# A change to a kernel

A Trainium2 kernel in Tile for eight cores. Each change is traced through the code before it is run; then its result is given, and at the end why.

## The inputs

From the reference program:

~~~python
D_MODEL = 1024
BATCH = 1
SEQ = 256
DEPTH = 2
ATT_GROUPS = ((128, 1), (512, 4), (2048, 16))
HEADS_PER_GROUP = 4
N_ATT_HEADS = HEADS_PER_GROUP * len(ATT_GROUPS)
ATT_HEAD_DIM = 64
ATT_WIDTH = N_ATT_HEADS * ATT_HEAD_DIM
ATT_OUT_WIDTH = HEADS_PER_GROUP * ATT_HEAD_DIM
BLOCK = 128
ALIBI_MAX = 8.0
NEG_INF = -1e30
RET_HEADS = 8
RET_KEY_DIM = 64
RET_VAL_DIM = 128
RET_QK_WIDTH = RET_HEADS * RET_KEY_DIM
RET_V_WIDTH = RET_HEADS * RET_VAL_DIM
RET_CHUNK = 128
ROPE_BASE = 10000.0
D_FF = 2816
N_EXPERTS = 8
TOP_K = 2
EPS = 1e-6
IN_SIZES = (ATT_WIDTH, ATT_WIDTH, ATT_WIDTH, RET_QK_WIDTH, RET_QK_WIDTH, RET_V_WIDTH, RET_V_WIDTH, D_MODEL, D_MODEL)
IN_COLS = sum(IN_SIZES)
IN_SPLIT_POINTS = tuple(int(v) for v in np.cumsum(IN_SIZES)[:-1])
kernel_name = 'hybrid_dilated_retention_moe_block'
_drawn_inputs = setup_float32
def setup_float32(seed: int = 0) -> dict:
    key = jax.random.key(0)
    ks = jax.random.split(key, 24)
    n_dense = (DEPTH + 1) // 2
    n_moe = DEPTH // 2
    f32 = jnp.float32
    def w(k, shape, fan_in):
        return jax.random.normal(k, shape, f32) * (fan_in ** -0.5)
    def gain(k, shape):
        return 1.0 + 0.05 * jax.random.normal(k, shape, f32)
    def bias(k, shape, scale):
        return scale * jax.random.normal(k, shape, f32)
    D = D_MODEL
    return {
        'x': jax.random.normal(ks[0], (BATCH, SEQ, D), f32),
        'c': jax.random.normal(ks[1], (BATCH, D), f32),
        'w_ada': w(ks[2], (DEPTH, D, 6 * D), D),
        'b_ada': bias(ks[3], (DEPTH, 6 * D), 0.02),
        'norm_pre_mix': gain(ks[4], (DEPTH, D)),
        'w_in': w(ks[5], (DEPTH, D, IN_COLS), D),
        'w_att_proj': w(ks[6], (DEPTH, ATT_OUT_WIDTH, D), ATT_OUT_WIDTH),
        'w_ret_proj': w(ks[7], (DEPTH, RET_V_WIDTH, D), RET_V_WIDTH),
        'w_mix_out': w(ks[8], (DEPTH, D, D), D),
        'norm_post_mix': gain(ks[9], (DEPTH, D)),
        'norm_pre_ffn': gain(ks[10], (DEPTH, D)),
        'w_ffn_gate': w(ks[11], (n_dense, D, D_FF), D),
        'w_ffn_up': w(ks[12], (n_dense, D, D_FF), D),
        'w_ffn_down': w(ks[13], (n_dense, D_FF, D), D_FF),
        'w_router': w(ks[14], (n_moe, D, N_EXPERTS), D),
        'b_router': bias(ks[15], (n_moe, N_EXPERTS), 0.01),
        'w_exp_gate': w(ks[16], (n_moe, N_EXPERTS, D, D_FF), D),
        'w_exp_up': w(ks[17], (n_moe, N_EXPERTS, D, D_FF), D),
        'w_exp_down': w(ks[18], (n_moe, N_EXPERTS, D_FF, D), D_FF),
        'norm_post_ffn': gain(ks[19], (DEPTH, D)),
    }
def setup_float32(seed=0):
    import zlib
    import numpy as np
    out = dict(_drawn_inputs(seed))
    spreads = {}
    factors = {'b_router': 8.0}
    for name, (base, spread) in spreads.items():
        noise = np.random.default_rng([zlib.crc32(name.encode()), seed]).standard_normal(out[name].shape)
        drawn = base * np.exp(spread * noise) if base else spread * noise
        out[name] = __import__('jax').numpy.asarray(drawn.astype(out[name].dtype))
    for name, factor in factors.items():
        out[name] = (out[name] * factor).astype(out[name].dtype)
    return out
def setup_inputs():
    return {k: jnp.asarray(v).astype(jnp.bfloat16) for k, v in setup_float32(0).items()}
~~~

## The kernel

This version passes the check below. Parts that the changes do not touch are left out, as marked.

~~~python
import numpy as np
import concourse.bass as bass
from concourse import dve_ops, mybir
BF = mybir.dt.bfloat16
HF = mybir.dt.float16
I32 = mybir.dt.int32
U32 = mybir.dt.uint32
F32 = mybir.dt.float32
A = mybir.ActivationFunctionType
O = mybir.AluOpType
AX = mybir.AxisListType.X
MESH = ("core_a", "core_b", "hbm")
GROUPS = [list(range(8))]
P = 128
EPS = 1e-6
WINDOW = 4
def input_shard_spec():
    return {
        "x": (None, None, MESH),
        "c": (None, MESH),
        "w_ada": (None, MESH, None),
        "norm_pre_mix": (None, MESH),
# ... lines 23 to 43 left out
    lg = np.log1p(-np.exp2(-5.0 - np.arange(8)))
# ... lines 45 to 47 left out
    core = np.zeros((8, 128, 256 + 768 + 2), np.float64)
# ... lines 49 to 60 left out
def kernel(tc, ins, outs):
# ... lines 62 to 68 left out
    iota_d = nc.inline_tensor(np.tile(np.arange(512, dtype=np.float16), (128, 1)), name="iota_tab")
    pid = nc.sync.partition_id()
    with (
        tc.sbuf_pool(name="const", bufs=1) as cp,
        tc.sbuf_pool(name="wts", bufs=6) as wp,
        tc.sbuf_pool(name="gp", bufs=2) as gpp,
        tc.sbuf_pool(name="comm", bufs=1) as cm,
        tc.sbuf_pool(name="work", bufs=2) as wk,
        tc.psum_pool(name="ps", bufs=7) as pp,
        tc.psum_pool(name="pw", bufs=1) as pwp,
    ):
        def psum(shape, dt=F32, name="ps"):
            return pp.tile(shape, dt, name=name, tag="ps")
        issued = []
        paced = mybir.DependencyInfo(mybir.DependencyClass.Sync, mybir.DependencyReason.SCHED_ONLY)
        def dma(out, in_, window=WINDOW):
            i = nc.sync.dma_start(out=out, in_=in_)
            if len(issued) >= window:
                tc.add_manual_dep(i.ins, issued[-window].ins.name, paced, reason="bound the load queue")
            issued.append(i)
            return i
        adma = nc.scalar.dma_start
        c_bf = cp.tile([P, 1], BF, name="c_bf")
        dma(out=c_bf[:], in_=ins["c"][:, :].rearrange("a (p o) -> (a p) o", o=1))
        xn = cp.tile([P, 2, P], BF, name="xn")
        dma(out=xn[:], in_=ins["x"][0, :, :].rearrange("(t p) d -> p t d", p=P))
        ada0 = wp.tile([P, 6144], BF, name="ada0", tag="W")
        for a in (0, 1024):
            dma(out=ada0[:, a : a + 1024], in_=ins["w_ada"][0, :, a : a + 1024])
        sv = cp.tile([20, P], BF, name="sv")
        tc.keep_in_program_order(nc.scalar.preload_act_table_set("exp_and_others"))
        pida = nc.scalar.partition_id()
        idf = cp.tile([P, P], F32, name="idf")
        adma(out=idf[:], in_=id_d[:, :])
        adma(out=sv[0:12, :], in_=ins["b_ada"].rearrange("l (v s p) -> s (l v) p", v=6, s=8)[bass.ds(pida, 1), :, :].rearrange("s a p -> (s a) p"))
        adma(out=sv[12:14, :], in_=ins["norm_pre_mix"][:, :])
        cf = cp.tile([P, 4], F32, name="cf")
        tc.keep_in_program_order(nc.scalar.activation(cf[:, 0:1], c_bf[:], A.Tanh, scale=0.5))
        tc.keep_in_program_order(nc.scalar.preload_act_table_set("natural_log_exp_and_others"))
        for i, n in enumerate(("norm_pre_mix", "norm_post_mix", "norm_pre_ffn", "norm_post_ffn")):
            if i:
                nc.gpsimd.dma_start(out=sv[12 + 2 * i : 14 + 2 * i, :], in_=ins[n][:, :])
        iota = cp.tile([P, 512], HF, name="iota")
        rope = cp.tile([P, 2, 256], F32, name="rope")
        core = cp.tile([P, 1026], F32, name="core")
        def load_w_in(l):
            w = wp.tile([P, 8, 960], BF, name=f"w_in{l}", tag="W")
            gt = gpp.tile([P, 6144], BF, name=f"gp{l}", tag="gp")
            wg = gt[:, 0:2048].rearrange("p (k c) -> p k c", k=8)
            src = ins["w_in"][l].rearrange("(k p) c -> p k c", p=P)
            def ld(dst0, n, base, step):
                off = nc.sync.snap(base + step * pid) if step else base
                dma(out=w[:, :, dst0 : dst0 + n], in_=src[:, :, bass.ds(off, n)])
            def ldj(dst0, base):
                off = nc.sync.snap(base + 64 * (pid // 2))
                dma(out=w[:, :, dst0 : dst0 + 64], in_=src[:, :, bass.ds(off, 64)])
            def ldk(dst, n, base, step):
                off = nc.sync.snap(base + step * pid)
                for k in (0, 4):
                    dma(out=dst[:, k : k + 4, :], in_=src[:, k : k + 4, bass.ds(off, n)])
            ld(0, 64, 2304, 64)
            ld(64, 64, 2816, 64)
            if l == 0:
                dma(out=rope[:], in_=rope_d[:, :, :])
            ldk(w[:, :, 256:384], 128, 3328, 128)
            ldj(384, 1536)
            ldj(448, 1792)
            ldj(512, 2048)
            ldj(576, 0)
            ldj(640, 256)
            if l == 0:
                cdst = core_d.rearrange("a p c -> (a p) c")[bass.ds(nc.sync.snap(pid * 128), 128), :]
                dma(out=core[:, 0:256], in_=cdst[:, 0:256])
                dma(out=core[:, 1024:1026], in_=cdst[:, 1024:1026])
            ldj(704, 768)
            ldj(768, 1024)
            ldj(832, 512)
            ldj(896, 1280)
            if l == 0:
                dma(out=core[:, 256:640], in_=cdst[:, 256:640])
                dma(out=core[:, 640:1024], in_=cdst[:, 640:1024])
            ldk(w[:, :, 128:256], 128, 4352, 128)
            if l == 0:
                for a in range(2048, 6144, 1024):
                    dma(out=ada0[:, a : a + 1024], in_=ins["w_ada"][0, :, a : a + 1024])
            for dst0, base in ((128, 6400), (0, 5376)):
                ldk(wg[:, :, dst0 : dst0 + 128], 128, base, 128)
            return w, wg, gt
        def load_proj(l, gt):
            wa = gt[0:64, 2048:2560].rearrange("p (j c) -> p j c", j=4)
            wr = gt[:, 2560:3584].rearrange("p (k c) -> p k c", k=8)
            wm = gt[:, 3584:4736].rearrange("p (k c) -> p k c", k=8)
            dma(out=wa, in_=ins["w_att_proj"][l].rearrange("(j p) c -> p j c", p=64))
            for dst, n in ((wr, "w_ret_proj"), (wm, "w_mix_out")):
                for k in (0, 4):
                    dma(out=dst[:, k : k + 4, 0:P], in_=ins[n][l, k * P : (k + 4) * P, :].rearrange("(k p) c -> p k c", p=P))
            return wa, wr, wm
        def load_ffn(gate, up, down, name, w=None):
            window = WINDOW if w is None else 6
            if w is None:
                w = wp.tile([P, 8704], BF, name=name, tag="W")
            g = w[:, 0:2816].rearrange("p (k c) -> p k c", k=8)
            u = w[:, 2816:5632].rearrange("p (k c) -> p k c", k=8)
            d = w[:, 5632:8704].rearrange("p (k c) -> p k c", k=3)
            for dst, srcw in ((g, gate), (u, up)):
                for k0, k1 in ((0, 3), (3, 6), (6, 8)):
                    dma(out=dst[:, k0:k1, :], in_=srcw[k0 * P : k1 * P, :].rearrange("(k p) c -> p k c", p=P), window=window)
            for k in range(2):
                dma(out=d[:, k, :], in_=down[k * P : (k + 1) * P, :], window=window)
            dma(out=d[0:96, 2, :], in_=down[256:352, :], window=window)
            return g, u, d, w
        w_in = [load_w_in(0)]
        adma(out=iota[:], in_=iota_d[:, :])
        proj = [load_proj(0, w_in[0][2])]
        ffn0 = load_ffn(ins["w_ffn_gate"][0], ins["w_ffn_up"][0], ins["w_ffn_down"][0], "ffn0")
        ada1 = wp.tile([P, 6144], BF, name="ada1", tag="W")
        for a in range(0, 6144, 1024):
            dma(out=ada1[:, a : a + 1024], in_=ins["w_ada"][1, :, a : a + 1024])
        w_in.append(load_w_in(1))
        proj.append(load_proj(1, w_in[1][2]))
        wrt = cp.tile([P, 8], BF, name="wrt")
        dma(out=wrt[:], in_=ins["w_router"][0, :, :])
        br = cp.tile([1, 8], BF, name="br")
        dma(out=br[:], in_=ins["b_router"][:, :])
        tri = cp.tile([P, P], BF, name="tri")
        nc.gpsimd.dma_start(out=tri[:], in_=tri_d[:, :])
        experts = []
        for e in range(8):
            if e < 6:
                experts.append(load_ffn(ins["w_exp_gate"][0, e], ins["w_exp_up"][0, e], ins["w_exp_down"][0, e], f"exp{e}"))
        def late_expert(e):
            experts.append(load_ffn(ins["w_exp_gate"][0, e], ins["w_exp_up"][0, e], ins["w_exp_down"][0, e], f"exp{e}", experts[e - 6][3]))
        idb = cp.tile([P, P], BF, name="idb")
        nc.vector.tensor_copy(idb[:], idf[:])
        idh = cp.tile([P, P], HF, name="idh")
        nc.vector.tensor_copy(idh[:], idf[:])
        ones_m = cp.tile([P, P], BF, name="ones_m")
        nc.vector.memset(ones_m[:], 1.0)
        ones_v = cp.tile([P, P], BF, name="ones_v")
        nc.vector.memset(ones_v[:], 1.0 / 128)
        eps_t = cp.tile([P, 1], F32, name="eps_t")
        nc.vector.memset(eps_t[:], EPS)
        eps4_t = cp.tile([P, 1], F32, name="eps4_t")
        nc.vector.memset(eps4_t[:], 4 * EPS)
        hs = cm.tile([P, 8, 768], BF, name="hs")
        hsf = hs[:].rearrange("p a b -> p (a b)").bitcast(HF)
        big = hsf[:, 0:2048].rearrange("p (r c) -> p r c", r=8)
        retd = hsf[:, 2048:4096].rearrange("p (r c) -> p r c", r=8)
        mrgd = hsf[:, 4096:6144].rearrange("p (r c) -> p r c", r=8)
        hsf3 = hsf.rearrange("p (r c) -> p r c", r=8)
        red = cm.tile([P, 8, 512], BF, name="red")
        redd = red[:].rearrange("p a b -> p (a b)").bitcast(HF)[:, 0:2048].rearrange("p (r c) -> p r c", r=8)
        find = red[:].rearrange("p a b -> p (a b)")[:, 0:2048].rearrange("p (t r d) -> p t r d", t=2, r=8)
        sd = cm.tile([P, 8, 24], F32, name="sd")
        e1d = cm.tile([P, 8, 24], F32, name="e1d")
        attd = red[0:64].rearrange("p a b -> p (a b)").bitcast(HF)[:, 2048:3072].rearrange("p (r c) -> p r c", r=8)
        modA = cm.tile([P, 8, 2], F32, name="modA")
        modB = cm.tile([P, 8, 4], F32, name="modB")
        modC = cm.tile([P, 8, 6], F32, name="modC")
        shared = [t[:] for t in (hs, red, sd, e1d, modA, modB, modC)]
        with tc.collective(replica_groups=GROUPS, shared_outs=shared, sems=36) as cc:
            nsem = [0]
            def xchg(dst, src, **kw):
                s = cc.sems[nsem[0]]
                nsem[0] += 1
                inc = cc.remote_dma_broadcast_einops(dst, src, remote_sem=s, **kw)
                cc.wait_inc(s, inc, acquire=[dst])
            hot = pwp.tile([P, 512], F32, name="hot")
            def warm(n, after=None):
                for i in range(n):
                    src = iota[:]
                    if i == 0 and after is not None:
                        src = after
                    m = nc.tensor.matmul(hot[:, 0 : src.free_size()], idb[:], src, start=True, stop=True, skip_group_check=True)
                    tc.keep_in_program_order(m)
            def table(name):
                i = nc.scalar.preload_act_table_set(name)
                tc.keep_in_program_order(i)
            def act(o, i, f, **kw):
                nc.scalar.activation(o, i, f, **kw)
            nc.vector.tensor_scalar(cf[:, 1:2], cf[:, 0:1], 0.5, 0.5, O.mult, O.add)
            nc.vector.tensor_tensor(cf[:, 3:4], cf[:, 1:2], c_bf[:], O.mult)
            ca = cp.tile([P, 2], BF, name="ca")
            nc.vector.tensor_copy(ca[:, 0:1], cf[:, 3:4])
            nc.vector.tensor_tensor(ca[:, 1:2], cf[:, 3:4], ca[:, 0:1], O.subtract)
            svT = cp.tile([P, 20], F32, name="svT")
            def transpose_vectors():
                pst = psum([P, 20], BF)
                tc.keep_in_program_order(nc.tensor.transpose(pst[:], sv[:], idb[0:20, 0:20]))
                nc.vector.tensor_copy(svT[:], pst[:])
            x = cp.tile([P, 2, P], F32, name="xres")
            nc.vector.tensor_copy(x[:], xn[:])
            mod = cp.tile([P, 12], F32, name="mod")
            def mod_part(ada, l, v0, nv, dst, late=False):
                ps = psum([P, nv * 8, 2])
                for v in range(nv):
                    for s in range(8):
                        o = ((v0 + v) * 8 + s) * P
                        nc.tensor.matmul(ps[:, v * 8 + s, :], ada[:, o : o + P], ca[:], start=True, stop=True)
                src = wk.tile([P, 8, nv], F32, name=f"ms{l}{v0}", bufs=1)
                lo = wk.tile([P, nv * 8], F32, name=f"ml{l}{v0}", bufs=1)
                tc.keep_in_program_order(nc.vector.tensor_copy(lo[:], ps[:, :, 1]))
                nc.vector.tensor_tensor(
                    src[:].rearrange("p s v -> p v s"),
                    ps[:, :, 0].rearrange("p (v s) -> p v s", v=nv),
                    lo[:].rearrange("p (v s) -> p v s", v=nv), O.add)
                xchg(dst[:], src[:], rearrange="R p S v -> S p R v")
                if (l, v0) == (0, 0):
                    transpose_vectors()
                if late:
                    return
                mod_recv(l, v0, nv, dst)
            def mod_recv(l, v0, nv, dst):
                o = l * 6 + v0
                nc.vector.tensor_reduce(mod[:, o : o + nv], dst[:].rearrange("p r v -> p v r"), AX, O.add)
                nc.vector.tensor_tensor(mod[:, o : o + nv], mod[:, o : o + nv], svT[:, o : o + nv], O.add)
            scal = cp.tile([P, 8], F32, name="scal")
            def pre_gain(l, ffn):
                o = l * 6 + 3 * ffn
                d = scal[:, l * 4 + 2 * ffn : l * 4 + 2 * ffn + 1]
                g = svT[:, 12 + 4 * ffn + l : 13 + 4 * ffn + l]
                nc.vector.scalar_tensor_tensor(d, mod[:, o + 1 : o + 2], 1.0, g, O.add, O.mult)
            def post_gain(l, ffn):
                o = l * 6 + 3 * ffn
                d = scal[:, l * 4 + 2 * ffn + 1 : l * 4 + 2 * ffn + 2]
                g = svT[:, 14 + 4 * ffn + l : 15 + 4 * ffn + l]
                nc.vector.tensor_tensor(d, mod[:, o + 2 : o + 3], g, O.mult)
            def gather_sum(dst, n):
                nc.vector.tensor_reduce(dst, sd[:, :, 0:n].rearrange("p r c -> p c r"), AX, O.add)
            def rstd(dst, src, doubled=False):
                act(dst, src, A.Ln, bias=(eps4_t if doubled else eps_t)[:], scale=1.0 / 1024)
                act(dst, dst, A.Exp, scale=-0.5)
            def square_sum(dst, src):
                j = wk.tile([P, P], BF, name="jq", tag="h5", bufs=4)
                return nc.scalar.activation(j[:], src, A.Square, accum_out=dst)
            def residual_stats(nq=4):
                st = wk.tile([P, 2, nq], F32, name=f"st{nq}")
                for t in range(2):
                    tc.keep_in_program_order(square_sum(st[:, t, nq - 1 : nq], x[:, t, :]))
                return st
            sent = []
            def send_hidden(r, g2, sh, dummies=7):
                hn = wk.tile([P, 2, P], HF, name="hnn", tag="h5", bufs=4)
                xs = wk.tile([P, 256], HF, name="xs")
                nc.vector.tensor_scalar(hn[:, 0, :], x[:, 0, :], r[:, 0, :], None, O.mult)
                act(hn[:, 1, :], x[:, 1, :], A.Copy, scale=r[:, 1, :])
                tp = [psum([P, P], HF) for _ in range(2)]
                for t in range(2):
                    nc.tensor.transpose(tp[t][:], hn[:, t, :], idh[:])
                sent.append(nc.vector.tensor_scalar(xs[:, 0:P], tp[0][:], g2, sh, O.mult, O.add))
                act(xs[:, P:256], tp[1][:], A.Identity, scale=g2, bias=sh)
                xchg(big, xs[:], repeat="R p c -> S p R c")
                warm(dummies, xs[:])
                return big
            def first_norm():
                st = residual_stats(1)
                xchg(sd[:, :, 0:2], st[:].rearrange("p t c -> p (t c)"), repeat="R p c -> S p R c")
                r = wk.tile([P, 2, 1], F32, name="rxn", bufs=1)
                gather_sum(r[:].rearrange("p t c -> p (t c)"), 2)
                rstd(r[:], r[:])
                return send_hidden(r, scal[:, 0:1], mod[:, 0:1])
            def exchange_stats(yn, grow, st, doubled, dummies=12, waiting=None):
                nq = st.shape[2]
                gy = wk.tile([P, 2, P], F32, name="gy", tag="f", bufs=6)
                for t in range(2):
                    y = yn[t][:, 0:P]
                    nc.vector.tensor_tensor(gy[:, t, :], y, grow, O.mult)
                    square_sum(st[:, t, 0:1], y)
                    if t:
                        j = wk.tile([P, P], BF, name="j1", tag="h5", bufs=4)
                        nc.vector.scalar_tensor_tensor(j[:], gy[:, t, :], 1.0, gy[:, t, :], O.mult, O.mult, accum_out=st[:, t, 1:2])
                    else:
                        square_sum(st[:, t, 1:2], gy[:, t, :])
                    j = wk.tile([P, P], BF, name="j2", tag="h5", bufs=4)
                    nc.vector.scalar_tensor_tensor(j[:], gy[:, t, :], 2.0, x[:, t, :], O.mult, O.mult, accum_out=st[:, t, 2:3])
                    if nq > 4:
                        nc.vector.tensor_copy(st[:, t, 3:11], yn[t][:, P : P + 8])
                        nc.vector.tensor_tensor(st[:, t, 3:11], yn[t][:, P + 8 : P + 16], st[:, t, 3:11], O.add)
                n = 2 * nq
                xchg(sd[:, :, 0:n], st[:].rearrange("p t c -> p (t c)"), repeat="R p c -> S p R c")
                if waiting:
                    waiting()
                warm(dummies)
                s = wk.tile([P, 2, nq], F32, name=f"sum{nq}")
                gather_sum(s[:].rearrange("p t c -> p (t c)"), n)
                ry = wk.tile([P, 2, 1], F32, name="ryn", bufs=1)
                rx = wk.tile([P, 2, 1], F32, name="rxn", bufs=1)
                u = wk.tile([P, 2, 1], F32, name="un", bufs=1)
# ... lines 357 to 359 left out
                nc.vector.tensor_tensor(u[:], u[:], ry[:], O.mult)
                last = nc.vector.tensor_tensor(u[:], s[:, :, nq - 1 : nq], u[:], O.add)
                rstd(rx[:], u[:])
                with tc.issue_after(last.ins):
                    for t in range(2):
                        nc.vector.scalar_tensor_tensor(x[:, t, :], gy[:, t, :], ry[:, t, :], x[:, t, :], O.mult, O.add)
                return s, ry, rx, last
            def norm_pair(yn, grow, st, g2, sh, doubled=False, dummies=(12, 7), waiting=None):
                _, ry, rx, _ = exchange_stats(yn, grow, st, doubled, dummies[0], waiting)
                return send_hidden(rx, g2, sh, dummies[1])
            def half_tanh(src):
                t = wk.tile([P, 256], F32, name="ht", tag="f", bufs=6)
                act(t[:], src, A.Tanh, scale=0.5)
                return t
            def mixer(l, h, mid, ahead, idle, between):
                w, wg, _ = w_in[l]
                wa, wr, wm = proj[l]
                def projT(c0, w=w):
                    ps = psum([P, 256])
                    for k in range(8):
                        nc.tensor.matmul(ps[:], w[:, k, c0 : c0 + P], h[:, k, :], start=(k == 0), stop=(k == 7))
                    return ps
                qk = projT(0)
                sw = wk.tile([P, 256], F32, name="sw", tag="f", bufs=6)
                for b in range(4):
                    q = b ^ 1
                    nc.scalar.copy(sw[b * 32 : b * 32 + 32, :], qk[q * 32 : q * 32 + 32, :])
                rc = wk.tile([P, 256], F32, name="rc", tag="f", bufs=6)
                nc.vector.tensor_tensor(rc[:], qk[:], rope[:, 0, :], O.mult)
                nc.vector.tensor_tensor(sw[:], sw[:], rope[:, 1, :], O.mult)
                qT = wk.tile([64, 256], HF, name="qT", tag="hm", bufs=7)
                kT = wk.tile([64, 256], HF, name="kT", tag="hm", bufs=7)
                nc.vector.tensor_tensor(kT[:], rc[64:128, :], sw[64:128, :], O.add)
                nc.vector.tensor_tensor(qT[:], rc[0:64, :], sw[0:64, :], O.add)
                v = wk.tile([P, 2, 320], HF, name="v", tag="B15", bufs=5)
                for t in range(2):
                    vp = psum([P, 320])
                    for k in range(8):
                        nc.tensor.matmul(vp[:], h[:, k, t * P : (t + 1) * P], w[:, k, 256:576], start=(k == 0), stop=(k == 7))
                    nc.scalar.copy(v[:, t, :], vp[:])
                qa = projT(576)
                qA = wk.tile([P, P], HF, name="qA", bufs=1)
                qt = wk.tile([P, P], F32, name="qt", tag="hm", bufs=7)
# ... lines 403 to 408 left out
                t0 = wk.tile([P, 256], HF, name="t0", tag="hm", bufs=7)
                t1 = wk.tile([P, P], HF, name="t1", bufs=1)
# ... lines 411 to 413 left out
                kA = wk.tile([P, 256], HF, name="kA", tag="hm", bufs=7)
                nc.scalar.copy(kA[:], ka[:])
                ro = psum([P, 256])
                nc.tensor.matmul(ro[:], v[:, 0, 0:P], t0[:], start=True, stop=False)
                nc.tensor.matmul(ro[:, P:256], v[:, 1, 0:P], t1[:], start=False, stop=True)
                sq = wk.tile([P, 256], BF, name="sq", tag="h5", bufs=4)
                act(sq[:], ro[:], A.Square)
                qb = projT(832)
                qB = wk.tile([64, P], HF, name="qB", bufs=1)
                kB = wk.tile([64, 256], HF, name="kB", tag="hm", bufs=7)
                nc.scalar.copy(kB[:], qb[64:128, :])
                qt2 = wk.tile([64, P], F32, name="qt2", tag="hm", bufs=7)
                nc.vector.tensor_scalar(qt2[:], qb[0:64, 0:P], core[0:64, 1024:1025], None, O.mult)
# ... lines 427 to 430 left out
                rr = wk.tile([P, 256], F32, name="rr", tag="f", bufs=6)
# ... lines 432 to 434 left out
                rq = wk.tile([P, 256], F32, name="rq", tag="f", bufs=6)
                nc.vector.scalar_tensor_tensor(rq[:], ro[:], 0.5, rr[:], O.mult, O.mult)
                s_sb = wk.tile([P, 3, 256], F32, name="s_sb", tag="A4", bufs=4)
                nm = wk.tile([P, 5], F32, name="nm")
                for g, (ql, kr) in enumerate(((qA[0:64, :], kA[0:64, :]), (qA[64:128, :], kA[64:128, :]), (qB[:], kB[:]))):
                    sp = psum([P, 256])
                    nc.tensor.matmul(sp[:], ql, kr, start=True, stop=True)
                    nc.vector.custom_op(
                        dve_ops.TENSOR_TENSOR_REDUCE_ADD_MIN, out=s_sb[:, g, :], in0=sp[:], in1=core[:, 256 + 256 * g : 512 + 256 * g],
                        s0=(3.0e38 if g == 0 else nm[:, g - 1 : g]), s1=-1.0, accum_out=nm[:, g : g + 1])
                gp = projT(128)
                mid()
                pb = wk.tile([P, 6, P], HF, name="pb", tag="B15", bufs=5)
                act(pb[:].rearrange("p a b -> p (a b)"), s_sb[:].rearrange("p g k -> p (g k)"), A.Exp, scale=-1.0, bias=nm[:, 2:3], accum_out=nm[:, 3:4])
                sg = half_tanh(gp[:])
                nc.vector.reciprocal(nm[:, 4:5], nm[:, 3:4])
                dg = wk.tile([P, P], HF, name="dg", bufs=1)
                nc.vector.tensor_scalar(dg[:], idf[:], nm[:, 4:5], None, O.mult)
                pT = wk.tile([P, 6, P], HF, name="pT", tag="B15", bufs=5)
                for i0, n in ((0, 4), (4, 2)):
# ... lines 455 to 457 left out
                    if i0:
                        nc.scalar.copy(pT[:, i0 : i0 + n, :], tp[:])
                    else:
                        nc.vector.tensor_copy(pT[:, i0 : i0 + n, :], tp[:])
                nc.vector.scalar_tensor_tensor(sg[:], sg[:], 1.0, gp[:], O.add, O.mult)
                rt = wk.tile([P, 256], HF, name="rt", tag="hm", bufs=7)
                nc.vector.tensor_tensor(rt[:], sg[:], rq[:], O.mult)
                xchg(retd, rt[:], repeat="R p c -> S p R c")
                ao = psum([64, P])
                for i in range(6):
                    g, t = i // 2, i % 2
                    nc.tensor.matmul(ao[:], v[:, t, 128 + 64 * g : 192 + 64 * g], pT[:, i, :], start=(i == 0), stop=(i == 5))
                at = wk.tile([64, P], HF, name="at", bufs=1)
                nc.scalar.copy(at[:], ao[:])
                xchg(attd, at[:], repeat="R p c -> S p R c")
                ahead()
                gr = projT(128, wg)
                ga = projT(0, wg)
                sr = half_tanh(gr[:])
                sa = half_tanh(ga[:])
                idle()
                rp = psum([P, 256])
                for k in range(8):
                    nc.tensor.matmul(rp[:], wr[:, k, :], retd[:, k, :], start=(k == 0), stop=(k == 7))
                nc.vector.scalar_tensor_tensor(sr[:], sr[:], 1.0, rp[:], O.add, O.mult)
                ap_ = psum([P, 256])
                for j in range(4):
                    nc.tensor.matmul(ap_[:], wa[:, j, :], attd[:, 2 * j : 2 * j + 2, :].rearrange("p a b -> p (a b)"), start=(j == 0), stop=(j == 3))
                nc.vector.scalar_tensor_tensor(sa[:], sa[:], 1.0, ap_[:], O.add, O.mult)
                mg = wk.tile([P, 256], HF, name="mg", tag="hm", bufs=7)
                merged = nc.vector.tensor_tensor(mg[:], sa[:], sr[:], O.add)
                xchg(mrgd, mg[:], repeat="R p c -> S p R c")
                table("natural_log_exp_and_others")
                with tc.issue_after(merged.ins):
                    between()
                warm(7, mg[:])
                n = P + 16 * l
                yn = [psum([P, n]) for _ in range(2)]
                for t in range(2):
                    for k in range(8):
                        nc.tensor.matmul(yn[t][:], mrgd[:, k, t * P : (t + 1) * P], wm[:, k, 0:n], start=(k == 0), stop=(k == 7))
                return yn
            def ffn_hidden(wts, h):
                g, u = wts[0], wts[1]
                table("silu_and_others")
                hid = wk.tile([P, 3, 256], HF, name="hid", tag="B15", bufs=5)
                for f in range(3):
# ... lines 505 to 511 left out
                    sg = wk.tile([P, 256], F32, name="fsg", tag="f", bufs=6)
# ... lines 513 to 516 left out
            def reduce_y(yb, between):
                xchg(redd, yb[:], rearrange="R p S c -> S p R c")
                between()
                warm(8)
                yn = [psum([P, P]) for _ in range(2)]
                for t in range(2):
                    for r in range(8):
                        nc.tensor.matmul(yn[t][:], redd[:, r, t * P : (t + 1) * P], idb[:], start=(r == 0), stop=(r == 7))
                return yn
            def ffn(wts, h, between):
                hid = ffn_hidden(wts, h)
                d = wts[2]
                yb = wk.tile([P, 8, 256], HF, name="yb", tag="A4", bufs=4)
                for m in range(8):
# ... lines 531 to 534 left out
                    if m % 2:
                        nc.scalar.copy(yb[:, m, :], ps[:])
                    else:
                        nc.vector.tensor_copy(yb[:, m, :], ps[:])
                return reduce_y(yb, between)
            def rows_of(dst, cols, n):
                hi = wk.tile([P, 4], BF, name="hir", bufs=1)
                lo = wk.tile([P, 4], F32, name="lor", bufs=1)
                nc.vector.tensor_copy(hi[:, 0:n], cols)
                nc.vector.tensor_tensor(lo[:, 0:n], cols, hi[:, 0:n], O.subtract)
                ps = psum([P, n, P])
                for j, v in enumerate((cols, lo[:])):
                    dg = wk.tile([P, n, P], BF, name="dgr", tag="f", bufs=6)
                    for i in range(n):
                        nc.vector.tensor_scalar(dg[:, i, :], idb[:], v[:, i : i + 1], None, O.mult)
                    nc.tensor.matmul(ps[:].rearrange("p a b -> p (a b)"), ones_m[:], dg[:].rearrange("p a b -> p (a b)"), start=(j == 0), stop=(j == 1))
                nc.scalar.copy(dst, ps[:].rearrange("p a b -> p (a b)"))
            def split(src, n, name):
                hl = wk.tile([P, 2, n], BF, name=name, bufs=1)
                nc.vector.tensor_copy(hl[:, 0, :], src)
                nc.vector.tensor_tensor(hl[:, 1, :], src, hl[:, 0, :], O.subtract)
                return hl
            def prep_wm():
                wm = proj[1][2]
                tp = psum([P, 8, P], BF)
                for k in range(8):
                    tc.keep_in_program_order(nc.tensor.transpose(tp[:, k, :], wm[:, k, 0:P], idb[:]))
                keep["tp"] = tp
            def prep_router():
                nat = wk.tile([P, 256], F32, name="nat", bufs=1)
                wm = proj[1][2]
                wmT = wk.tile([P, 8, P], BF, name="wmT", tag="A4", bufs=4)
                tc.keep_in_program_order(nc.scalar.copy(wmT[:], keep["tp"][:]))
                gg = wk.tile([P, 1], F32, name="gg", bufs=1)
                nc.vector.tensor_tensor(gg[:], scal[:, 5:6], scal[:, 6:7], O.mult)
                gw = wk.tile([P, 8], F32, name="gw", bufs=1)
# ... lines 571 to 580 left out
            def prep_x():
# ... lines 582 to 584 left out
                xg = wk.tile([P, 256], F32, name="xgr", tag="f", bufs=6)
                nc.vector.tensor_scalar(xg[:], pf[:], scal[:, 6:7], None, O.mult)
                hl = wk.tile([P, 2, 257], HF, name="hl", bufs=1)
# ... lines 588 to 591 left out
                sh = wk.tile([P, 2, P], HF, name="shb", tag="h5", bufs=4)
                nc.vector.tensor_copy(sh[:], hl[:, :, 256:257].to_broadcast([P, 2, P]))
                b8 = wk.tile([1, 8], BF, name="b8", bufs=1)
                tc.keep_in_program_order(nc.vector.tensor_scalar(b8[:], br[:], 0.125, None, O.mult))
                keep["hl"] = hl, sh, b8
            def prep_logits():
                hl, sh, b8 = keep["hl"]
                lp = psum([P, 3, 8])
                for t in range(2):
                    for i in range(2):
                        nc.tensor.matmul(lp[:, t, :], hl[:, i, t * P : (t + 1) * P], wrt[:], start=(i == 0), stop=(i == 1))
                for i in range(2):
                    nc.tensor.matmul(lp[:, 2, :], sh[:, i, :], wrt[:], start=(i == 0), stop=False)
                nc.tensor.matmul(lp[:, 2, :], ones_m[0:1, :], b8[:], start=False, stop=True)
                e1 = wk.tile([P, 24], F32, name="e1", bufs=1)
                nc.vector.tensor_copy(e1[:], lp[:].rearrange("p a b -> p (a b)"))
                xchg(e1d[:], e1[:], repeat="R p c -> S p R c")
            def early1():
                e1 = wk.tile([P, 24], F32, name="e1s", bufs=1)
                nc.vector.tensor_reduce(e1[:], e1d[:].rearrange("p r c -> p c r"), AX, O.add)
                nc.vector.tensor_copy(rope[:, 0, 0:P], keep["nat"][:, P:256])
                e1s.append(e1)
            def router_pair(yn, nat, st, e1):
                s, ry, rx, last = exchange_stats(yn, nat[:, 0:P], st, True, 20)
                lg = wk.tile([P, 2, 8], F32, name="lg", bufs=1)
                with tc.issue_after(last.ins):
                    for t in range(2):
                        nc.vector.scalar_tensor_tensor(lg[:, t, :], s[:, t, 3:11], ry[:, t, :], e1[:, 8 * t : 8 * t + 8], O.mult, O.add)
                for t in range(2):
                    nc.vector.scalar_tensor_tensor(lg[:, t, :], lg[:, t, :], rx[:, t, :], e1[:, 16:24], O.mult, O.add)
                xw = wk.tile([P, 2, P], HF, name="xw", tag="h5", bufs=4)
                for t in range(2):
                    nc.scalar.copy(xw[:, t, :], x[:, t, :])
                xchg(hsf3[:, :, 512:768], xw[:].rearrange("p t d -> p (t d)"), repeat="R p c -> S p R c")
                def hidden():
                    hn = wk.tile([P, 2, P], HF, name="hn", bufs=1)
                    tc.keep_in_program_order(nc.vector.tensor_scalar(hn[:, 0, :], x[:, 0, :], rx[:, 0, :], None, O.mult))
                    act(hn[:, 1, :], x[:, 1, :], A.Copy, scale=rx[:, 1, :])
                    return hn
                return lg, hidden
            def route2(pl, hidden):
                tp = wk.tile([P, 2, 8], F32, name="tp8", bufs=1)
                ix = wk.tile([P, 2, 8], U32, name="ix", bufs=1)
                ixf = wk.tile([P, 2, 2, 1], F32, name="ixf", bufs=1)
                sm = wk.tile([P, 2, 4], F32, name="sm", bufs=1)
                oh = wk.tile([P, 2, 2, 8], BF, name="oh", bufs=1)
                mk = wk.tile([P, 2, 8], BF, name="mk", bufs=1)
                mt = wk.tile([P, 8], BF, name="mt", bufs=1)
                cs = wk.tile([P, 9], BF, name="cs", bufs=1)
# ... lines 641 to 661 left out
                gt = gpp.tile([P, 6144], BF, name="gt", tag="gp")
                gtf = gt[:].bitcast(HF)
                G = gtf[:, 0:2048].rearrange("p (t i s) -> p t i s", t=2, i=2)
# ... lines 665 to 667 left out
                junk = wk.tile([P, 8], F32, name="junk")
                pin = tc.keep_in_program_order
                for t in range(2):
                    for i in range(2):
                        pin(nc.vector.scalar_tensor_tensor(junk[:], pq[:, t, 0:8], 1.0, oh[:, t, i, :], O.mult, O.mult, accum_out=sm[:, t, 2 * i : 2 * i + 1]))
                for a in (0, 256):
                    for t in range(2):
                        for i in range(2):
                            pin(nc.vector.tensor_scalar(G[:, t, i, a : a + 256], iota[:, a : a + 256], sm[:, t, 2 * i : 2 * i + 1], None, O.is_equal))
                tabf = wk.tile([1, 2, 16], F32, name="tabf", bufs=1)
                tabi = wk.tile([1, 2, 16], I32, name="tabi", bufs=1)
# ... lines 679 to 683 left out
                wt = wk.tile([P, 2, 3], F32, name="wt", bufs=1)
# ... lines 685 to 689 left out
                def combine():
# ... lines 691 to 694 left out
                    def turn():
                        tps = psum([P, 4, 256], HF)
                        for t in range(2):
                            for c in range(4):
                                pin(nc.tensor.transpose(tps[:, c, t * P : (t + 1) * P], Gw[:, t, c * P : (c + 1) * P], idh[:]))
                        pin(nc.scalar.copy(GwT, tps[:]))
                        return GwT
                    return turn
                return hn, tabi, G, combine
            def moe(hn, tabi, G, combine):
                hsel = wk.tile([P, 512], BF, name="hsel", tag="f", bufs=6)
# ... lines 706 to 718 left out
                yes = [wk.tile([P, 8, 256], BF, name=f"ye{i}", tag="A4", bufs=4) for i in range(2)]
                for e in range(6):
                    if e < 2:
                        tc.keep_in_program_order(nc.gpsimd.memset(yes[e][:], 0.0))
                    tc.keep_in_program_order(nc.gpsimd.memset(experts[e][2][96:128, 2, :], 0.0))
                why = "expert lengths and starts are clamped before they are stored"
                PE, ACT, DVE, POOL = (mybir.EngineType.PE, mybir.EngineType.Activation, mybir.EngineType.DVE, mybir.EngineType.Pool)
                pin = tc.keep_in_program_order
                def regs(row, n, eng, lo, hi):
                    ld, val = nc.values_load_multi_w_load_instructions(
                        tabi[0:1, row, 0:n], engines=[eng], min_val=lo, max_val=hi, skip_runtime_bounds_check_because=why)
                    for i in ld:
                        pin(i)
                    return val
                def shapes(eng, first, n, dims):
                    r = [eng.shape_register(first + e) for e in range(8)]
                    for e in (0, 4):
                        pin(eng.move_shape(r[e : e + 4], [[(1, n[i])] + dims for i in range(e, e + 4)]))
                    return r
# ... lines 738 to 746 left out
                yp = gpp.tile([P, 8, 768], BF, name="yp", tag="gp")
                hes = {0: hs}
                def unpack(e):
                    if 0 < e < 8:
                        hes[e] = wk.tile([P, 8, 256], BF, name="he", tag="A4", bufs=4)
                        pin(nc.vector.tensor_copy(hes[e][:], hs[:, :, bass.ds(oV[e], 256)]))
                def gu(e):
                    w = experts[e][3]
                    he = hes[e]
                    a = psum([P, 2, 256])
                    b = psum([P, 2, 256])
                    c = psum([P, 2, 256])
                    sil = wk.tile([P, 3, 256], BF, name="sil", tag="B15", bufs=5)
                    hid = wk.tile([P, 3, 256], BF, name="hide", tag="B15", bufs=5)
                    def mm(q, base, f):
                        for k in range(8):
                            o = base + k * 352 + f * P
                            pin(nc.tensor.matmul(q.shape_from_register(rP[e]), w[:, o : o + P], he[:, k, 0:256].shape_from_register(rP[e]), start=(k == 0), stop=(k == 7), skip_group_check=True))
                    for f in range(2):
                        mm(a[:, f, :], 0, f)
                    for f in range(2):
                        mm(b[:, f, :], 2816, f)
                    mm(c[:, 0, :], 0, 2)
                    mm(c[:, 1, :], 2816, 2)
                    sa, sc = rA2[e], rA[e]
                    vc = rV[e]
                    pin(nc.scalar.activation(sil[:, 0:2, :].shape_from_register(sa), a[:].shape_from_register(sa), A.Silu))
                    pin(nc.scalar.activation(sil[:, 2, :].shape_from_register(sc), c[:, 0, :].shape_from_register(sc), A.Silu))
                    for f, u in enumerate((b[:, 0, :], b[:, 1, :], c[:, 1, :])):
                        pin(nc.vector.custom_op(dve_ops.TENSOR_TENSOR_REDUCE, out=hid[:, f, :].shape_from_register(vc), in0=u.shape_from_register(vc), in1=sil[:, f, :].shape_from_register(vc), s0=0.0, s1=1.0))
                    return hid
                def down(e, hid):
                    d = experts[e][2]
                    ye = yes[e % 2]
                    for q in range(4):
# ... lines 782 to 792 left out
                    else:
                        pin(nc.gpsimd.tensor_copy(yp[:, :, bass.ds(oG[e], 256)], ye[:]))
                    if e < 2:
                        late_expert(e + 6)
                unpack(1)
                unpack(2)
                prev = gu(0)
                for e in range(1, 8):
                    cur = gu(e)
                    if e == 1:
                        GwT = turn()
                    unpack(e + 2)
                    down(e - 1, prev)
                    prev = cur
                down(7, prev)
                table("natural_log_exp_and_others")
                for a in (0, 256):
                    xchg(red[:, :, a : a + 256], yp[:, :, a : a + 256], rearrange="R p S c -> S p R c")
                warm(8)
                yn = [psum([P, P]) for _ in range(4)]
                ys = wk.tile([P, 4, P], HF, name="ys", tag="f", bufs=6)
                yt = [psum([P, P]) for _ in range(2)]
                for c in range(4):
                    for r in range(8):
                        nc.tensor.matmul(yn[c][:], red[:, r, c * P : (c + 1) * P], idb[:], start=(r == 0), stop=(r == 7))
                    if c % 2:
                        nc.vector.tensor_copy(ys[:, c, :], yn[c][:])
                    else:
                        nc.scalar.copy(ys[:, c, :], yn[c][:])
                for t in range(2):
                    for c in range(4):
                        nc.tensor.matmul(yt[t][:], GwT[:, c, t * P : (t + 1) * P], ys[:, c, :], start=(c == 0), stop=(c == 3))
                return yt
            def final(yt, grow):
                ym = wk.tile([P, 260], HF, name="ym", bufs=1)
                ss = wk.tile([P, 2], F32, name="ssn", bufs=1)
                for t in range(2):
                    square_sum(ss[:, t : t + 1], yt[t][:])
                    nc.vector.tensor_tensor(ym[:, t * P : (t + 1) * P], yt[t][:], grow, O.mult)
                sb = ym[:, 256:260].bitcast(BF)
                nc.vector.tensor_copy(sb[:, 0:2], ss[:])
                nc.vector.tensor_tensor(sb[:, 2:4], ss[:], sb[:, 0:2], O.subtract)
                xchg(hsf3[:, :, 0:260], ym[:], repeat="R p c -> S p R c")
                sr = wk.tile([P, 2], F32, name="srn", bufs=1)
                nc.vector.tensor_reduce(sr[:], hs[:, :, 256:260].rearrange("p r (h t) -> p t r h", h=2), mybir.AxisListType.XY, O.add)
                act(sr[:], sr[:], A.Ln, bias=eps_t[:], scale=1.0 / 1024)
                act(sr[:], sr[:], A.Exp, scale=-0.5)
                xo = wk.tile([P, 2, 8, P], BF, name="xo", tag="A4", bufs=4)
                tm = wk.tile([P, 8, P], HF, name="tm", tag="A4", bufs=4)
                act(tm[:], hsf3[:, :, P:256], A.Copy, scale=sr[:, 1:2])
                for a in (0, 4):
                    nc.vector.scalar_tensor_tensor(xo[:, 0, a : a + 4, :], hsf3[:, a : a + 4, 0:P], sr[:, 0:1], hsf3[:, a : a + 4, 512:640], O.mult, O.add)
                    nc.sync.dma_start(out=out[0, 0:P, a * P : (a + 4) * P], in_=xo[:, 0, a : a + 4, :].rearrange("p r d -> p (r d)"))
                nc.vector.tensor_tensor(xo[:, 1, :, :], tm[:], hsf3[:, :, 640:768], O.add)
                nc.scalar.dma_start(out=out[0, P:256, :], in_=xo[:, 1, :, :].rearrange("p r d -> p (r d)"))
            mod_part(ada0, 0, 0, 2, modA)
            pre_gain(0, 0)
            h = first_norm()
            keep = {}
            def gains0():
                mod_recv(0, 2, 4, modB)
                post_gain(0, 0)
                pre_gain(0, 1)
                post_gain(0, 1)
            rows0 = wk.tile([P, 256], F32, name="rows0", tag="A4", bufs=4)
            def rows():
                rows_of(rows0[:], scal[:, 1:4:2], 2)
                keep["st"] = residual_stats()
            def nothing():
                pass
            def mod0():
                mod_part(ada0, 0, 2, 4, modB, late=True)
                warm(2)
            yn = mixer(0, h, mod0, gains0, rows, nothing)
            h = norm_pair(yn, rows0[:, 0:P], keep["st"], scal[:, 2:3], mod[:, 3:4], True)
            st = residual_stats()
            def mod1():
                mod_part(ada1, 1, 0, 6, modC)
                for f in range(2):
                    pre_gain(1, f)
                    post_gain(1, f)
            yn = ffn(ffn0, h, mod1)
            h = norm_pair(yn, rows0[:, P:256], st, scal[:, 4:5], mod[:, 6:7], dummies=(8, 2), waiting=prep_wm)
            with tc.issue_after(sent[-1].ins):
                keep["nat"] = prep_router()
            warm(3)
            st = residual_stats(12)
            e1s = []
            yn = mixer(1, h, lambda: warm(4), prep_x, prep_logits, early1)
            lg, hidden = router_pair(yn, keep["nat"], st, e1s[0])
            yt = moe(*route2(lg, hidden))
            final(yt, rope[:, 0, 0:P])
~~~

## The check

Each version is built for the chip and then run in the instruction-level simulator with its race detector on. The run must end, and the outputs must be finite and agree with the reference within bounds. A version can fail by a data race, a semaphore race, a deadlock, NaN or inf, wrong values, a read of memory that it has not written, or a refusal by the build. The simulator fills memory that was never written with NaN and refuses most reads of bytes that still belong to an earlier tile. Tile gives a tile its slot at its first write; tiles of one tag take their slots in the order in which the code first writes them, while other ready work may be reordered; a deadlock over slots is found when the kernel is built. The race detector takes semaphore waits and drains, with what follows from them, as order. Queue order serves between TensorE's matmuls and transposes, except in the row-tile case below; on another engine it does not order a compute instruction's write after an earlier compute instruction's read, whatever the distance. It also counts as data races, when nothing orders them, two engines on one PSUM bank and 32-partition quadrant, reads included; two matmuls from different row tiles of one tiling mode into one bank and quadrant; and two Pool instructions in which different Q7 cores both read or both write the same 16 partitions, the cores being counted from each operand's start partition. A wait on an engine's compute instruction covers its earlier compute instructions. Most reads of SBUF or PSUM bytes last written under another tensor's name are refused, padding included.

## Change 1, to the kernel above

~~~diff
--- before.py
+++ after.py
@@ -87,6 +87,8 @@
                 tc.add_manual_dep(i.ins, issued[-window].ins.name, paced, reason="bound the load queue")
             issued.append(i)
             return i
+        def gate(piece, event):
+            tc.add_manual_dep(piece.ins, event.ins.name, paced, reason="let an exchange go first")
         adma = nc.scalar.dma_start
         c_bf = cp.tile([P, 1], BF, name="c_bf")
         dma(out=c_bf[:], in_=ins["c"][:, :].rearrange("a (p o) -> (a p) o", o=1))
@@ -176,7 +178,7 @@
             for k in range(2):
                 dma(out=d[:, k, :], in_=down[k * P : (k + 1) * P, :], window=window)
             dma(out=d[0:96, 2, :], in_=down[256:352, :], window=window)
-            return g, u, d, w
+            return g, u, d, w, issued[-9:]
         w_in = [load_w_in(0)]
         adma(out=iota[:], in_=iota_d[:, :])
         proj = [load_proj(0, w_in[0][2])]
@@ -307,6 +309,7 @@
                     tc.keep_in_program_order(square_sum(st[:, t, nq - 1 : nq], x[:, t, :]))
                 return st
             sent = []
+            keep = {}
             def send_hidden(r, g2, sh, dummies=7):
                 hn = wk.tile([P, 2, P], HF, name="hnn", tag="h5", bufs=4)
                 xs = wk.tile([P, 256], HF, name="xs")
@@ -340,7 +343,7 @@
                     else:
                         square_sum(st[:, t, 1:2], gy[:, t, :])
                     j = wk.tile([P, P], BF, name="j2", tag="h5", bufs=4)
-                    nc.vector.scalar_tensor_tensor(j[:], gy[:, t, :], 2.0, x[:, t, :], O.mult, O.mult, accum_out=st[:, t, 2:3])
+                    keep["st", nq] = nc.vector.scalar_tensor_tensor(j[:], gy[:, t, :], 2.0, x[:, t, :], O.mult, O.mult, accum_out=st[:, t, 2:3])
                     if nq > 4:
                         nc.vector.tensor_copy(st[:, t, 3:11], yn[t][:, P : P + 8])
                         nc.vector.tensor_tensor(st[:, t, 3:11], yn[t][:, P + 8 : P + 16], st[:, t, 3:11], O.add)
@@ -468,7 +471,7 @@
                     g, t = i // 2, i % 2
                     nc.tensor.matmul(ao[:], v[:, t, 128 + 64 * g : 192 + 64 * g], pT[:, i, :], start=(i == 0), stop=(i == 5))
                 at = wk.tile([64, P], HF, name="at", bufs=1)
-                nc.scalar.copy(at[:], ao[:])
+                keep["at", l] = nc.scalar.copy(at[:], ao[:])
                 xchg(attd, at[:], repeat="R p c -> S p R c")
                 ahead()
                 gr = projT(128, wg)
@@ -485,7 +488,7 @@
                     nc.tensor.matmul(ap_[:], wa[:, j, :], attd[:, 2 * j : 2 * j + 2, :].rearrange("p a b -> p (a b)"), start=(j == 0), stop=(j == 3))
                 nc.vector.scalar_tensor_tensor(sa[:], sa[:], 1.0, ap_[:], O.add, O.mult)
                 mg = wk.tile([P, 256], HF, name="mg", tag="hm", bufs=7)
-                merged = nc.vector.tensor_tensor(mg[:], sa[:], sr[:], O.add)
+                merged = keep["mg", l] = nc.vector.tensor_tensor(mg[:], sa[:], sr[:], O.add)
                 xchg(mrgd, mg[:], repeat="R p c -> S p R c")
                 table("natural_log_exp_and_others")
                 with tc.issue_after(merged.ins):
@@ -619,10 +622,10 @@
                         nc.vector.scalar_tensor_tensor(lg[:, t, :], s[:, t, 3:11], ry[:, t, :], e1[:, 8 * t : 8 * t + 8], O.mult, O.add)
                 for t in range(2):
                     nc.vector.scalar_tensor_tensor(lg[:, t, :], lg[:, t, :], rx[:, t, :], e1[:, 16:24], O.mult, O.add)
-                xw = wk.tile([P, 2, P], HF, name="xw", tag="h5", bufs=4)
+                xw = wk.tile([P, 2, P], HF, name="xw", bufs=1)
                 for t in range(2):
                     nc.scalar.copy(xw[:, t, :], x[:, t, :])
-                xchg(hsf3[:, :, 512:768], xw[:].rearrange("p t d -> p (t d)"), repeat="R p c -> S p R c")
+                keep["xw"] = xw
                 def hidden():
                     hn = wk.tile([P, 2, P], HF, name="hn", bufs=1)
                     tc.keep_in_program_order(nc.vector.tensor_scalar(hn[:, 0, :], x[:, 0, :], rx[:, 0, :], None, O.mult))
@@ -799,6 +802,8 @@
                 prev = gu(0)
                 for e in range(1, 8):
                     cur = gu(e)
+                    if e == 7:
+                        xchg(hsf3[:, :, 512:768], keep["xw"][:].rearrange("p t d -> p (t d)"), repeat="R p c -> S p R c")
                     if e == 1:
                         GwT = turn()
                     unpack(e + 2)
@@ -848,7 +853,6 @@
             mod_part(ada0, 0, 0, 2, modA)
             pre_gain(0, 0)
             h = first_norm()
-            keep = {}
             def gains0():
                 mod_recv(0, 2, 4, modB)
                 post_gain(0, 0)
@@ -882,3 +886,8 @@
             lg, hidden = router_pair(yn, keep["nat"], st, e1s[0])
             yt = moe(*route2(lg, hidden))
             final(yt, rope[:, 0, 0:P])
+            piece = [w[4] for w in experts]
+            gate(piece[0][6], sent[1])
+            gate(piece[3][0], keep["at", 1])
+            gate(piece[3][7], keep["mg", 1])
+            gate(piece[4][4], keep["st", 12])
~~~

### Trace

1. The hunks, in order.
 - `gate` adds a Sync edge from a load to a later event.
 - `load_ffn` returns a fifth element, `issued[-9:]`.
 - `keep = {}` moves up, before `send_hidden`.
 - The `j2` op, the `at` copy and the `mg` add have their instruction handles stored in `keep`.
 - `xw` leaves tag `h5` for its own one-slot tag, and its `xchg` is replaced by `keep["xw"] = xw`.
 - `moe` issues that `xchg` into `hsf3[:, :, 512:768]` at `e == 7`, after `gu(7)`.
 - Four gates are added at the end, on pieces of experts 0, 3 and 4.

2. Do the indices and names hold? `load_ffn` issues 3 + 3 loads for gate and up, 2 for `d`, and 1 for the tail, so `issued[-9:]` is exactly its own nine. Indices 0, 4, 6 and 7 exist: [6] and [7] are the two `d` rows, and [4] is the second `up` piece. The five-element tuple is read by index only: `wts[0], wts[1]`, `wts[2]`, `experts[e][2]`, `experts[e][3]`, `experts[e - 6][3]`, and `w[4]` in `piece`. No unpacking into four names is printed. This closes by the indexing.

3. Do the `keep` keys collide? `keep["st"]` holds a tile. The new keys are `("st", 4)` and `("st", 12)`, which are tuples. Both are written in `exchange_stats`, where `nq = st.shape[2]` is bound. `("at", 1)` and `("mg", 1)` come from `mixer(1, ...)`. The dictionary now exists before its first use, and the old later `keep = {}` is removed, so nothing is lost. The gates run inside the collective block, after every key has been set.

4. Which `sent` entry is index 1? `first_norm` appends entry 0, the `norm_pair` after `mixer(0)` appends entry 1, and the `norm_pair` after `ffn` appends entry 2. So `piece[0][6]` waits for the add of layer 0's second normalisation.

5. Can the gates close a cycle? `sent[1]` needs `ada0`, `w_in0`, `proj0` and `core`. All are loaded before the experts in the code, and none has an edge to an expert piece. `at` of layer 1 needs `w_in1`, `gp1`, `ffn0` and `ada1`, also loaded earlier. `mg` of layer 1 adds `proj1` and, through `prep_logits`, `wrt` and `br`, issued before the expert loop. `("st", 12)` needs layer 1's `yn`. No event reads an expert tile; those are first read in `moe`. The edges all point from a later-needed load to an event that does not need it.

6. Slots of tag `W`, 6 of them: `ada0`, `w_in0`, `ffn0`, `ada1`, `w_in1` and `exp0` fill all six. `exp1` to `exp5` take the slots that `ada0`, `w_in0`, `ffn0`, `ada1` and `w_in1` free. Does delaying `exp3` until `at` of layer 1 hold a slot that something before `at` wants? No tile of tag `W` follows `exp5`, and the late experts reuse `experts[e - 6][3]`. The order of first writes stays 3, 4, 5.

7. Window edges: `piece[3][0]` holds `piece[3][4]` through the window of 4, which in turn holds `piece[3][8]`. Pieces [3][1] to [3][3] hang on the last pieces of expert 2. All chains run forwards to the late experts, which use window 6. The late loads are issued inside `moe`, after every gate event. Anything behind a gated load on SP is either another expert load or the final output, so in-order issue on SP adds no need that precedes an event.

8. The `xw` tile: 2 × 128 fp16 is 512 bytes a partition, one slot, no reuse. It is written by the two `nc.scalar.copy` calls in `router_pair` and read only by the moved exchange. Nothing printed writes `x` or `xw` afterwards. Tag `h5` loses one user and keeps its four slots. The total of SBUF cannot be formed from the printed lines, and growth is half a KiB.

9. What do the bytes `hsf3[:, :, 512:768]` hold while the experts run? `unpack(e)` reads `hs[:, :, bass.ds(oV[e], 256)]`, which can reach past column 512 when a start is high. Formerly `xw` lay there; now it has not arrived. Is that unwritten memory? `big`, `retd` and `mrgd` cover flat elements 0:2048, 2048:4096 and 4096:6144 of `hsf`, and 8 × 768 is 6144, so every byte has been written, under the tensor `hs`.

10. Could those stale bytes give NaN or wrong values? They are fp16 read as bf16. A bf16 NaN or inf needs bits 14 to 7 all ones, while a finite fp16 value never has bits 14 to 10 all ones, so they are finite. The matmuls take `he[:, k, 0:256].shape_from_register(rP[e])`, so columns beyond the expert's length are not used there. Whatever `xw` supplied was equally arbitrary to an expert.

11. Is the moved write ordered after the reads of `hs`? `gu(0)` reads `hs` directly at columns 0:256. `unpack(1)` and `unpack(2)` come before the loop. Trip e = 1 does `unpack(3)`, e = 5 does `unpack(7)`, and e = 6 and 7 call `unpack(8)` and `unpack(9)`, which do nothing because of `if 0 < e < 8`. So every read of `hs` by an expert precedes the exchange in the code. `hs` is in `shared_outs`, and the collective's ready signals to its peers are what tells a sender that the destination is free. The final exchange into columns 0:260 already overwrites bytes that `unpack` reads.

12. Is the arrival ordered before its reader? `cc.wait_inc(s, inc, acquire=[dst])` comes with the call, and `final` reads `hsf3[:, a : a + 4, 512:640]` and `[:, :, 640:768]` after it in the code. `final`'s own exchange writes 0:260, disjoint from 512:768. The number of `xchg` calls is unchanged, so `cc.sems` still suffices, and each call has its own semaphore.

13. Can the exchange block others for ever? Its source is ready long before e = 7. If the send were hoisted ahead of the Pool copies of `down`, a queue could wait for peers whose `unpack(7)` needs those copies: `unpack(7)` needs a slot of `A4` freed by `gu(5)`, which follows `down(3)` in pinned PE order, which needs `ye` copied out. The send writes the same `dst` locally as well, and `unpack(7)` reads that range, so a tracked write of `dst` falls after it on every core. The queue of the send is not printed, and the Trainium skill does not say. Nothing printed puts the send ahead of those reads.

14. The omitted lines of `moe`, `route2`, `down` and `mixer` are not guessed at. The Trainium skill's page on DMA requires a wait on the full completion semaphore before data is used, and `wait_inc` supplies it.

15. Weighing: the gates are acyclic, the keys and indices hold, and the moved exchange lands after the last read of `hs`. The riskiest new access is the remote write into `hsf3[:, :, 512:768]` beside the dynamic reads in `unpack`; it is closed by the place of the `xchg` after `unpack(7)` together with `acquire=[dst]`. The remaining doubt is a hang from a hoisted send. The forecast is that the version passes.

Verdict before the run: it passes the check (chance of passing: 77 in 100).

### Result

The version failed with a data race.

~~~text
concourse.bass_interp.WorkerRaceCondition: Worker process crashed during simulation: 1 (exit code 1), 3 (exit code 1), 4 (exit code 1), 6 (exit code 1), 7 (exit code 1), 8 (exit code 1)
Worker 1 raised bass_rust.RaceCondition: Multi-core race on hs_298: prior op issued by core 0, current op issued by core 5 (detected on core 0)
WRITE(hs_298) without proper synchronization with prior op READ(hs_298) which is core 0 DVE instruction #225, but this WRITE is only synchronized with core 0 DVE instructions through #201.
Prior Instruction I-1921 : DVE TensorCopy out=[dt.bfloat16@he_1920_set:[[2048, 128], [1, 2048]]] in=[dt.bfloat16@hs_298_set:R[DVE_tmp_4247][[6144, 128], [768, 8], [1, 256]]]  update:S[DVE_88]++1 layer=timed_kernel
Current Instruction I-2290 :  PL RemoteDMABroadcastHostgenTriggerAnt wait:S[DVE_88]>=228 out=[dt.float16@hs_298_set+512:[[6144, 128], [768, 8], [1, 256]]] in=[dt.float16@xw_1368_set:[[256, 128], [1, 256]]] contiguous_bytes=512 remote_sem=121 remote_sem_name=collective_20_88 local_sem_update=SyncUpdate(sync_type='semaphore', id=157, ant_name='DMAHOSTGEN1_88', update_mode='sem-add-imm', update_value=16, update_reg=None) src_stride_d=0 src_stride_i=262144 src_stride_j=0 dst_stride_s=1536 dst_stride_i=262144 dst_stride_j=0 dim_i=128 dim_j=1 dst_shared=False cce=0 cce_dtype=0 replica_group_size=8 p [cut]
Prior Instruction Traceback:
File "kernel.py", line 887, in kernel
yt = moe(*route2(lg, hidden))
File "kernel.py", line 809, in moe
unpack(e + 2)
File "kernel.py", line 755, in unpack
pin(nc.vector.tensor_copy(hes[e][:], hs[:, :, bass.ds(oV[e], 256)]))
Current Instruction Traceback:
File "kernel.py", line 887, in kernel
~~~

## Trying a fix

The message has core 5's send of `xw` write core 0's `hs` from column 512, with core 0's DVE #225, a copy in `unpack(e + 2)`, unordered before it; which trip, it does not say. The send knows core 0's DVE only through #201. Its wait `S[DVE_88]>=228` counts core 5's own DVE. The new `xchg` at `e == 7` follows the sender's unpacks, yet nothing has come from a peer since its unpacks, and `cc.wait_inc` covers later accesses on its own core, not a peer's earlier reads. A repair needs peer evidence that the reads ended, or those reads behind the arrival. Sending before `unpack(1)` gives the latter, since `acquire=[dst]` then holds every unpack. The earlier `mrgd` reads are covered by the statistics behind `x`. `final` needs no change: its send follows `red`.

~~~diff
--- before.py
+++ after.py
@@ -798,4 +798,5 @@
                     if e < 2:
                         late_expert(e + 6)
+                xchg(hsf3[:, :, 512:768], keep["xw"][:].rearrange("p t d -> p (t d)"), repeat="R p c -> S p R c")
                 unpack(1)
                 unpack(2)
@@ -803,6 +804,4 @@
                 for e in range(1, 8):
                     cur = gu(e)
-                    if e == 7:
-                        xchg(hsf3[:, :, 512:768], keep["xw"][:].rearrange("p t d -> p (t d)"), repeat="R p c -> S p R c")
                     if e == 1:
                         GwT = turn()
~~~

Every dynamic read of `hs` now follows the arrival from all eight cores, as before the change, while the exchange still stands after routing. `gu(0)` reads only columns 0:256. The number of exchanges and the space are unchanged, and `xw` keeps its own slot. The send needs nothing from an expert, so no circle forms through `unpack`. The left-out dispatch likely writes only columns 0:512. What remains is a fault in the gates that the race hid. Chance of passing: 87 in 100.

The patched version passed the check.

The pass confirms that sending before `unpack(1)` orders the peers' reads; the gates and `xw`'s own slot passed with it, none tested alone, and the version was not run on a chip. It cures the fault, but every `unpack` waits for the arrival again, as before the change. "A repair needs" lists two ways; a destination without earlier readers also serves. The dispatch's columns were guessed from left-out lines.

## Why change 1 failed

Rule, from the message: a push must be ordered after each receiver's earlier reads of the bytes that it writes. Before the change the unpacks came after the push and waited for its arrival.

On a chip the pushed columns likely lie past the 512 gathered ones (`hsel` is `[P, 512]`) and matmuls take `rP[e]` columns, so only the checker objects (not run).

The trace in hindsight. Step 11 went wrong. It found that every `unpack` precedes the exchange in the code, then closed with "the collective's ready signals to its peers are what tells a sender that the destination is free", without finding which event on a peer such a signal would follow. Its precedent, the exchange into columns 0:260, was not examined either: the `red` exchange stands between it and the unpacks.

Step 13 repeats the error in "a tracked write of `dst` falls after it on every core": tracking on the sender covers the sender's own reads. Step 15 named the right access and closed it by program order and `acquire=[dst]`, which holds back this core's later accesses and no sender. Step 14's appeal to `wait_inc` concerns arrival too, not the earlier reads.

Asking which message from a peer comes after its `unpack(7)` and before the push would have shown that none is printed. On the hang doubted in step 13: the failing run stopped at the race, and the patched version sends earlier in the code.

To carry over. When a push to all cores is moved behind local reads of its destination, look for data or a signal received from each peer that follows that peer's reads, or keep the reads behind the arrival; program order and `acquire=` on the sender do not cover them.
